# A change to a kernel

A Trainium2 kernel in raw Bass. Each change is traced through the code before it is run; then its result is given, and at the end why.

## The inputs

From the reference program:

~~~python
D_MODEL = 1024
BATCH = 1
SEQ = 256
DEPTH = 2
N_MEM = 256
RMS_EPS = 1e-6
MAX_POS_OFFSET = 1024
MASK_VALUE = -1e30
SSM_GROUPS = 32
SSM_GROUP_CH = 16
SSM_WIDTH = SSM_GROUPS * SSM_GROUP_CH
SSM_STATE = 64
MLA_HEADS = 8
MLA_Q_RANK = 512
MLA_KV_RANK = 256
MLA_NOPE = 64
MLA_ROPE = 32
MLA_V = 64
MLA_WIDTH = MLA_HEADS * MLA_V
ROPE_THETA = 10000.0
Q_BLOCK = 128
HG_HEADS = 4
HG_DK = 128
HG_DV = 128
HG_WIDTH = HG_HEADS * HG_DK
HG_CHUNK = 64
X_HEADS = 4
X_HEAD_DIM = 128
X_WIDTH = X_HEADS * X_HEAD_DIM
D_FF = -(-(8 * D_MODEL) // (3 * 256)) * 256
N_BRANCH = 3
IN_SPLITS = [SSM_WIDTH, MLA_Q_RANK, MLA_KV_RANK, MLA_ROPE,
             HG_HEADS * HG_DK, HG_HEADS * HG_DK, HG_HEADS * HG_DV, HG_HEADS * HG_DV,
             N_BRANCH * D_MODEL]
D_IN = sum(IN_SPLITS)
HEAD_DIM = 64
SWA_Q_HEADS = 8
SWA_KV_HEADS = 2
WINDOW = 128
BLOCK = 128
DIFF_HEADS = 4
DIFF_QK_DIM = 64
DIFF_V_DIM = 2 * DIFF_QK_DIM
D_FF_2 = ((8 * D_MODEL // 3 + 127) // 128) * 128
EPS = 1e-6
def setup_inputs(seed=0):
    out = dict(first_inputs(seed))
    for name, value in second_inputs(seed + 1).items():
        if name != "x":
            out[name + "_2"] = value
    return out
def setup_inputs(seed=0):
    import zlib
    import numpy as np
    out = dict(_drawn_inputs(seed))
    spreads = {}
    factors = {'ssm_lam_re': 8.0,
     'ssm_lam_im': 2.754,
     'ssm_b_re': 3.882,
     'ssm_b_im': 3.739,
     'ssm_c_re': 3.892,
     'ssm_c_im': 3.839,
     'ssm_log_step': 2.934,
     'mla_q_norm': 6.066,
     'norm_cross': 5.526,
     'norm_mem': 2.714,
     'qn_a_2': 8.0,
     'kn_a_2': 8.0,
     'sink_2': 8.0,
     'qn_b_2': 5.236,
     'kn_b_2': 5.571,
     'lk2_2': 3.676,
     'subln_2': 3.592,
     'g_ffn_2': 3.082,
     'conv_b_2': 4.446}
    for name, (base, spread) in spreads.items():
        noise = np.random.default_rng([zlib.crc32(name.encode()), seed]).standard_normal(out[name].shape)
        drawn = base * np.exp(spread * noise) if base else spread * noise
        out[name] = __import__('jax').numpy.asarray(drawn.astype(out[name].dtype))
    for name, factor in factors.items():
        out[name] = (out[name] * factor).astype(out[name].dtype)
    return out
~~~

## The kernel

This version passes the check below. Parts that the changes do not touch are left out, as marked.

~~~python
import itertools
from contextlib import ExitStack
import numpy as np
import concourse.bass as bass
from concourse import mybir
ALU = mybir.AluOpType
ACT = mybir.ActivationFunctionType
F32 = mybir.dt.float32
F32R = mybir.dt.float32r
I32 = mybir.dt.int32
U8 = mybir.dt.uint8
AX_X = mybir.AxisListType.X
P = 128
S = 256
TT = S // P
DM = 1024
KT = DM // P
# ... lines 18 to 23 left out
HEADS = 8
# ... lines 25 to 37 left out
RSLOTS = 4
HSLOTS = 3
# ... lines 40 to 42 left out
def build(nc, T, out):
    with ExitStack() as ctx:
# ... lines 45 to 52 left out
        XN = sb("XN", [P, TT, DM])
        HTH = nc.alloc_sbuf_tensor_at("HTH", [P, KT, S], F32R, offset=ht_at)
        HTF = nc.alloc_sbuf_tensor_at("HTF", [P, KT, S], F32, offset=ht_at)
        HTL = nc.alloc_sbuf_tensor_at("HTL", [P, KT, S], F32R, offset=htl_at)
        HTLF = nc.alloc_sbuf_tensor_at("HTLF", [P, KT, S], F32, offset=htl_at)
        A = sb("A", [P, 6144])
# ... lines 59 to 67 left out
        OT = nc.alloc_sbuf_tensor_at("OT", [P, 8, S], F32, offset=ot_at)
        OTR = nc.alloc_sbuf_tensor_at("OTR", [P, 8, S], F32R, offset=ot_at)
# ... lines 70 to 72 left out
        W = sb("W", [P, RSLOTS, WCOLS])
        WH = sb("WH", [P, HSLOTS, WCOLS], F32R)
        WL = sb("WL", [P, HSLOTS, WCOLS], F32R)
        IDENT = sb("IDENT", [P, P])
# ... lines 77 to 118 left out
        sem = Sems()
        flat = lambda t: t[:, :, :].rearrange("p a b -> p (a b)")
        aff = A[:, 0:FT * S].rearrange("p (f t) -> p f t", t=S)
        gates = A[:, :].rearrange("p (t n) -> p t n", t=TT)
# ... lines 123 to 147 left out
        merged = XN
        oHG = (OTR[:, 0:4, :], OTR[:, 4:8, :])
# ... lines 150 to 152 left out
        oML = OT[:, 4:8, :]
# ... lines 154 to 170 left out
        for name, rows in R1_ROWS:
# ... lines 172 to 181 left out
        bank_order = [(0, 0), (1, 0), (0, 1), (1, 1)]
# ... lines 183 to 205 left out
        split_before = {}
        chunk_before = {}
# ... lines 208 to 210 left out
        def ahead(name):
            upto = split_before[name]
            while (upto < len(splits) and upto < split_before[name] + AHEAD
                   and splits[upto][0] < chunk_before[name] + RSLOTS):
                upto += 1
            return upto
        def wait_full(eng, name, split_to=None):
            b, n = group[name]
            if split_to:
                split_to(ahead(name))
            eng.wait_ge(sem[f"bank_full{b}"], n)
        def bank(name):
            return banks[group[name][0]]
# ... lines 224 to 226 left out
        all_maps = [(tag, l, h) for l in range(DEPTH) for tag, n in (("mla", HEADS), ("cross", XH)) for h in range(n)]
        all_maps += [("a2", l, i) for l in range(DEPTH) for i in range(SWQ + 2 * DFH)]
        map_at = {m: n + 1 for n, m in enumerate(all_maps)}
        with_probs = [m for m in all_maps if m[0] != "a2" or m[2] >= SWQ and m[2] % 2 == 1]
        probs_at = {m: n + 1 for n, m in enumerate(with_probs)}
# ... lines 232 to 247 left out
        def _(pe):
# ... lines 249 to 252 left out
            def begin(*name):
                while done["n"] % BANKS in unfinished:
                    done["n"] += 1
                b = done["n"] % BANKS
                done["n"] += 1
                use = uses[b] = uses.get(b, 0) + 1
                unfinished.add(b)
                assert name not in group, name
                group[name] = (b, use)
                if use > 1:
                    pe.wait_ge(sem[f"bank_free{b}"], use - 1)
                return banks[b]
            def end(ins, *name):
                split_before[name] = len(splits)
                chunk_before[name] = len(chunks)
                unfinished.discard(group[name][0])
                ins.then_inc(sem[f"bank_full{group[name][0]}"], 1)
            def freed(*name):
                wait_freed(pe, name)
            def chunk(name, srcs, k, cols, low="dve"):
                n = len(chunks)
                chunks.append((name, srcs, k, cols))
                if low is None:
                    pe.wait_ge(sem[f"w_full{n % RSLOTS}"], raw_full(n))
                    return n, W[:, n % RSLOTS, 0:k * cols].rearrange("p (k n) -> p k n", k=k)
                m = len(splits)
                splits.append((n, low))
                split_of[n] = m
                s, v = low_done(m)
                pe.wait_ge(sem[s], v)
                chunk_release[n] = (s, v)
                return n, [w[:, m % HSLOTS, 0:k * cols].rearrange("p (k n) -> p k n", k=k) for w in (WH, WL)]
# ... lines 285 to 289 left out
            def release_with(n, gname):
                released(n, f"bank_full{group[gname][0]}", group[gname][1])
            def release(n, ins):
                s = f"w_used{n % RSLOTS}"
                open_at[s] = open_at.get(s, 0) + 1
                ins.then_inc(sem[s], 1)
                released(n, s, open_at[s])
            def rows(name, l, k0, k, c0, cols):
                w = T[name][l]
                return [w[k0 * P:(k0 + k) * P, c0:c0 + cols].rearrange("(k p) n -> p k n", p=P)]
            def product(out, a, b, at_a, at_b, start, stop):
                if not isinstance(a, (list, tuple)):
                    return pe.matmul(out, at_a(a), at_b(b), start=start, stop=stop, skip_group_check=True)
                for i, (x, y) in enumerate(((0, 0), (0, 1), (1, 0))):
                    m = pe.matmul(out, at_a(a[x]), at_b(b[y]), start=(start and i == 0), stop=(stop and i == 2),
                                  skip_group_check=True)
                return m
# ... lines 307 to 309 left out
            def token_steps(tag, wname, l, act, K, c0, cols, low="dve", kstep=2, halves=None):
                ps = [begin(*tag, tt) for tt in range(TT)]
                for k0 in range(0, K, kstep):
                    src, slot = act, lambda k: k
                    if halves and k0 // kstep % 2:
                        n, w = chunk(tag, rows(wname, l, k0, kstep, c0, cols), kstep, cols, "both")
                        src, slot = halves, half_slot
                    else:
                        n, w = chunk(tag, rows(wname, l, k0, kstep, c0, cols), kstep, cols, low)
                    need_rows(act, k0 + kstep)
                    for tt in range(TT):
                        for k in range(kstep):
                            m = product(ps[tt][:, 0:cols], src, w,
                                        lambda a: a[:, slot(k0 + k), tt * P:tt * P + P], lambda b: b[:, k, :],
                                        k0 + k == 0, k0 + k == K - 1)
                        if k0 + kstep == K:
                            end(m, *tag, tt)
                    if k0 + kstep == K:
                        release_with(n, (*tag, TT - 1))
                    else:
                        release(n, m)
                    yield
# ... lines 332 to 340 stand in the diff
                        for h in range(2):
                            m = product(ps[tt, h][:, :], act, w,
                                        lambda a: a[:, at + k, tt * P:tt * P + P],
                                        lambda b: b[:, 0, h * 512:h * 512 + 512], k == 0, k == K - 1)
                            if k == K - 1:
                                end(m, *tag, tt, h)
                    if k == K - 1:
                        release_with(n, (*tag, 1, 1))
# ... lines 349 to 363 stand in the diff
                            chunk_seen(k)
                            ready(k)
                        m = product(ps[tt, h][:, :], act, ws[k][1], lambda a: a[:, slot(k), tt * P:tt * P + P],
                                    lambda b: b[:, 0, h * 512:h * 512 + 512], k == 0, k == K - 1)
                        if (tt, h) == bank_order[-1] and k == K - 2:
                            release(ws[k][0], m)
                    end(m, *tag, tt, h)
                release_with(ws[K - 1][0], (*tag, *bank_order[-1]))
                yield
            def raw_T(n, j, tag):
                for tt in range(TT) if tag else ():
                    freed(*tag, tt, j // 2)
                ps = begin("hT", n, j)
                for k in range(2):
                    for tt in range(TT):
                        m = pe.transpose(ps[:, k * S + tt * P:k * S + tt * P + P],
                                         X[:, tt, (2 * j + k) * P:(2 * j + k) * P + P], IDENT[:, :])
                end(m, "hT", n, j)
            def token_row(n):
                pe.wait_ge(sem["rstd"], n + 1)
                ps = begin("rb", n)
                for tt in range(TT):
# ... lines 386 to 405 stand in the diff
            def feature_steps(tag, wname, l, act, K, c0, tiles, low="dve", kstep=2, extra=0):
                cols = tiles * P + extra
                ps = [begin(*tag, j) for j in range((tiles + 1) // 2)]
                if extra:
                    kr = begin(*tag, "kr")
                for k0 in range(0, K, kstep):
                    n, w = chunk(tag, rows(wname, l, k0, kstep, c0, cols), kstep, cols, low)
                    need_rows(act, k0 + kstep)
                    last = k0 + kstep == K
                    for j in range(tiles):
                        for k in range(kstep):
                            m = product(ps[j // 2][:, (j % 2) * S:(j % 2) * S + S], w, act,
                                        lambda a: a[:, k, j * P:j * P + P], lambda b: b[:, k0 + k, :],
                                        k0 + k == 0 and j % 2 == 0, k0 + k == K - 1)
                        if last and (j % 2 == 1 or j == tiles - 1):
                            end(m, *tag, j // 2)
                    if extra:
                        for tt in range(TT):
                            for k in range(kstep):
                                m = product(kr[:, tt * extra:(tt + 1) * extra], act, w,
                                            lambda a: a[:, k0 + k, tt * P:tt * P + P],
                                            lambda b: b[:, k, tiles * P:cols],
                                            k0 + k == 0 and tt == 0, k0 + k == K - 1)
                        if last:
                            end(m, *tag, "kr")
                    if last:
                        release_with(n, (*tag, "kr" if extra else (tiles - 1) // 2))
                    else:
                        release(n, m)
                    yield
            def norm_T(n, rows=XN):
                for j in range(KT // 2):
# ... lines 438 to 440 left out
                    ps = begin("hT", n, j)
                    for k in range(2):
                        for tt in range(TT):
                            m = pe.transpose(ps[:, k * S + tt * P:k * S + tt * P + P],
                                             rows[:, tt, (2 * j + k) * P:(2 * j + k) * P + P], IDENT[:, :])
                    end(m, "hT", n, j)
# ... lines 447 to 449 left out
            def need_rows(act, k):
                while any(act is t for t in (HT, *whole.values())) and fresh and k > fresh[0][1]:
                    freed(*fresh.pop(0)[0])
            HT = (HTH, HTL)
            def scores(tag, m, qT, kT):
                ps = begin(tag, "s", m)
# ... lines 456 to 458 left out
                end(ins, tag, "s", m)
            def probs_T(tag, m):
                ps = begin(tag, "t", m)
                for kt in range(TT):
                    for tt in range(TT):
                        ins = pe.transpose(ps[:, kt * S + tt * P:kt * S + tt * P + P],
                                           p_buf(tag, m[1])[:, tt, kt * P:kt * P + P], IDENT[:, :])
                end(ins, tag, "t", m)
            def parameters():
                pe.wait_ge(sem["params"], 16 * N_PARAMS)
                pe.wait_ge(sem["ls_rows"], 1)
                ps = begin("par")
                pe.transpose(ps[:, 0:NR1], R1[0:NR1, :], IDENT[0:NR1, 0:NR1])
                pe.transpose(ps[:, C3:CLS], R3[0:4 * PAIRS + KT, :], IDENT[0:4 * PAIRS + KT, 0:4 * PAIRS + KT])
                m = pe.transpose(ps[:, CLS:CLS + 32], LSB, IDENT[0:32, 0:32])
                end(m, "par")
            pe.wait_ge(sem["mix_rows"], 16)
            pe.wait_ge(sem["consts"], 1)
            ps = begin("par0")
            m = pe.transpose(ps[:, 0:16], R1[0:16, :], IDENT[0:16, 0:16])
            end(m, "par0")
            def ssm_b(l):
                pe.wait_ge(sem["ssm_rows"], 16 * 12 * (l + 1))
                for c in range(2):
                    ps = begin("bT", l, c)
                    for q in range(4):
                        m = pe.transpose(ps[:, q * P:q * P + P], brow[c][:, 4 * q:4 * q + 4, :].rearrange("p a b -> p (a b)"),
                                         IDENT[:, :])
                    end(m, "bT", l, c)
            def ssm_c(l):
                for c in range(2):
                    ps = begin("cT", l, c)
                    for q in range(4):
                        m = pe.transpose(ps[:, q * P:q * P + P], crow[c][:, q, :, :].rearrange("p a b -> p (a b)"),
                                         IDENT[:, :])
                    end(m, "cT", l, c)
            def ssm_in(l, q):
# ... lines 496 to 499 left out
                for j in range(4):
                    ps = begin("bu", l, q, j)
# ... lines 502 to 505 left out
                    end(m, "bu", l, q, j)
            def ssm_out(l, q):
                pe.wait_ge(sem["ct_ready"], 2 * (l + 1))
                pe.wait_ge(sem["states"], 4 * l + q + 1)
                ps = begin("y", l, q)
# ... lines 511 to 514 left out
                end(m, "y", l, q)
# ... lines 516 to 535 left out
            def to_T(tag, src, tiles, wait=None):
                if wait:
                    pe.wait_ge(*wait)
                for j in range((tiles + 1) // 2):
                    ps = begin(*tag, j)
                    for k in range(min(2, tiles - 2 * j)):
                        for tt in range(TT):
                            m = pe.transpose(ps[:, k * S + tt * P:k * S + tt * P + P], src(tt, 2 * j + k), IDENT[:, :])
                    end(m, *tag, j)
            nrm = 0
            for l in range(DEPTH):
# ... lines 547 to 557 left out
                def ssm_u(*qs):
                    src = HTLF
                    ws = {}
                    for half in range(2):
                        for q in qs:
                            if half == 0:
                                begin("u", l, q)
                                cols = T["w_in"][l][:, q * P:q * P + P].rearrange("(k p) n -> p k n", p=P)
# ... lines 566 to 604 left out
                if l == 0:
                    ssm_b(0)
                    pe.wait_ge(sem["params_later"], 16 * N_LATER)
                    ps = begin("par2")
                    for c in range(DEPTH):
                        m = pe.transpose(ps[:, c * NR2:(c + 1) * NR2], R2[c][0:NR2, :], IDENT[0:NR2, 0:NR2])
                    end(m, "par2")
# ... lines 612 to 637 left out
                token_out(("uq", l, 0), "mla_w_uq", l, qlT, 4, 0, 512, low=None)
                latent_sums()
                token_out(("uq", l, 1), "mla_w_uq", l, qlT, 4, 512, 256, low=None)
                if l == 0:
                    ssm_out(l, 2)
                for h in range(2):
                    token_out(("ukv", l, h), "mla_w_ukv", l, kvlT, 2, h * 512, 512, low=None)
# ... lines 645 to 647 left out
                for n in range(2):
                    if l == 0 and n == 1:
                        ssm_out(l, 3)
                    token_out(("gate", l, n), "w_in", l, HTF, KT, 3360 + 512 * n, 512, low=None, halves=mix_half)
                level(l, 0)
                for n in range(2, 6):
                    token_out(("gate", l, n), "w_in", l, HTF, KT, 3360 + 512 * n, 512, low=None, halves=mix_half)
# ... lines 655 to 657 left out
                def glu(h):
                    token_out(("glu", l, h, 1), "ssm_w_glu", l, UT, 4, DM + h * 512, 512, low=None, halves=glu_half)
                    token_out(("glu", l, h, 0), "ssm_w_glu", l, UT, 4, h * 512, 512, low=None, halves=glu_half)
                def mla_in(which, tok):
                    for j in range(HEADS // 2):
                        ps = begin(which, l, j)
                        for k in range(2):
                            for tt in range(TT):
                                m = pe.transpose(ps[0:QD, k * S + tt * P:k * S + tt * P + P],
                                                 tok[:, tt, (2 * j + k) * QD:(2 * j + k) * QD + QD], IDENT[:, :])
                        end(m, which, l, j)
# ... lines 669 to 679 left out
                for tt in range(TT):
                    ps = begin("ho", l, tt)
# ... lines 682 to 687 left out
                    end(m, "ho", l, tt)
                mla_in("qT", qtok)
                glu(1)
                to_T(("hoT", l), lambda tt, h: HV[:, tt, h * P:h * P + P], 4, wait=(sem["ho_ready"], 2 * (l + 1)))
# ... lines 692 to 694 left out
                token_out_wide(("yh", l), "hg_w_o", l, oHG, 4, low="both")
                input_from("hT", nrm)
                nrm += 1
                feature_out(("ck", l), "x_w_kv", l, HT, KT, 0, 4, low="pool")
                token_out(("cv", l), "x_w_kv", l, HT, KT, 512, 512, low="pool")
                def mla_pv(h):
                    freed("mla", "t", (l, h))
                    if h % 2 == 0:
                        begin("mo", l, h // 2)
                    ps = bank(("mo", l, h // 2))
                    for kt in range(TT):
                        m = pe.matmul(ps[64 * (h % 2):64 * (h % 2) + 64, 0:S], vtok[:, kt, h * VD:h * VD + VD],
                                      PT[h % 2][:, kt, :], start=(kt == 0), stop=(kt == TT - 1), skip_group_check=True)
                    if h % 2 == 1:
                        end(m, "mo", l, h // 2)
                for h in range(HEADS + 3):
                    if h < HEADS:
                        freed("qT", l, h // 2)
                        freed("kT", l, h // 2)
                        scores("mla", (l, h), qTm[0:QD, h, :], kTm[0:QD, h, :])
                    if 2 <= h < HEADS + 2:
                        pe.wait_ge(sem["probs"], probs_at["mla", l, h - 2])
# ... lines 717 to 726 stand in the diff
                queries = feature_steps(("cq", l), "x_w_q", l, HT, KT, 0, 4)
                next(queries)
                for j in range(2, 4):
                    raw_T(nrm, j, ("wo", l))
                for _ in queries:
                    pass
                nrm += 1
                for j in range(2):
                    freed("ck", l, j)
                    freed("cq", l, j)
                    freed("cv", l, j)
                for h in range(XH + 3):
                    if h < XH:
                        scores("cross", (l, h), cqT[:, h, :], ckT[:, h, :])
# ... lines 741 to 743 left out
                    if h >= 3:
                        g = h - 3
                        freed("cross", "t", (l, g))
                        ps = begin("co", l, g)
# ... lines 748 to 750 left out
                        end(m, "co", l, g)
                    if h == XH + 1:
                        input_from("co", l, per=1, tiles=XH)
                        output = wide_steps(("xo", l), "x_w_o", l, HT, 4, low="pool", after=nrm, at=4)
# ... lines 755 to 758 left out
                def ffn(tag, wup, wdown, l, n, before, after):
                    input_from("hT", n)
                    for j in range(FT // 2):
# ... lines 762 to 764 left out
                        ps = [begin(tag, l, 2 * j + i) for i in range(2)]
                        for k0 in range(0, KT, 2):
                            srcs = [T[wup][l][k0 * P:(k0 + 2) * P, half * DFF + 2 * j * P:half * DFF + 2 * (j + 1) * P]
                                    .rearrange("(k p) n -> p k n", p=P) for half in range(2)]
                            c, w = chunk((tag, l, j), srcs, 2, 512)
                            need_rows(HT, k0 + 2)
                            for i in range(2):
                                for half in range(2):
                                    for k in range(2):
                                        c0 = half * 256 + i * P
                                        m = product(ps[i][:, half * S:half * S + S], w, HT,
                                                    lambda a: a[:, k, c0:c0 + P], lambda b: b[:, k0 + k, :],
                                                    k0 + k == 0 and half == 0, k0 + k == KT - 1)
                                if k0 + 2 == KT:
                                    end(m, tag, l, 2 * j + i)
                            if k0 + 2 == KT:
                                release_with(c, (tag, l, 2 * j + 1))
                            else:
                                release(c, m)
                            if (j, k0) == (0, 0):
                                raw_T(n, 2, before)
                                raw_T(n, 3, before)
                            if (j, k0) == (0, KT - 2):
                                token_row(n)
                    ps = {(tt, h): begin(tag + "d", l, tt, h) for tt in range(TT) for h in range(2)}
# ... lines 790 to 794 left out
                    for k in range(FT if after is None else FT - 2):
                        c, w = chunk((tag + "d", l), rows(wdown, l, k, 1, 0, DM), 1, DM)
                        seen(k)
                        low_ready(k)
                        for tt in range(TT):
                            for h in range(2):
                                m = product(ps[tt, h][:, :], inner if k < 4 else HT, w,
                                            lambda a: a[:, k % KT, tt * P:tt * P + P],
                                            lambda b: b[:, 0, h * 512:h * 512 + 512], k == 0, k == FT - 1)
                                if k == FT - 1:
                                    end(m, tag + "d", l, tt, h)
                        if k == FT - 1:
                            release_with(c, (tag + "d", l, 1, 1))
                        else:
                            release(c, m)
                    if after is not None:
                        for _ in last_two((tag + "d", l), wdown, l, HT, FT, ps, after, "dve", lambda k: k % KT,
# ... lines 812 to 816 left out
            for l in range(DEPTH):
# ... lines 818 to 822 left out
                def qk_T(unit, js):
                    pe.wait_ge(sem["roped2"], NU * l + unit + 1)
                    for j in js:
                        ps = begin("qk2", l, j)
                        for k in range(2):
                            for tt in range(TT):
                                m = pe.transpose(ps[:, k * S + tt * P:k * S + tt * P + P], srcs[2 * j + k](tt), IDENT[:, :])
                        end(m, "qk2", l, j)
                def proj(j, kstep=2):
                    return token_steps(("p2", l, j), "w_in_2", l, HT2, KT, 512 * j, 512 if j < 4 else 256, low=None,
                                       kstep=kstep)
                def window_scores(h):
                    r = 64 * (h % 2)
                    ps = begin("a2", "s", (l, h))
# ... lines 837 to 960 left out
        def low_parts(eng, who, done, upto):
            for m in range(done[0], min(upto, len(splits))):
                n, low = splits[m]
                if low == who:
                    width = chunks[n][2] * chunks[n][3]
# ... lines 966 to 1037 left out
        def _(pool):
            count = [0]
            def link(ins):
                count[0] += 1
                ins.then_inc(sem["pool_chain"], 1)
                pool.wait_ge(sem["pool_chain"], count[0])
            def signal(ins, name, value):
                ins.then_inc(sem[name], 1)
                pool.wait_ge(sem[name], value)
# ... lines 1047 to 1096 left out
            def both_parts(m):
                n, _ = splits[m]
                width = chunks[n][2] * chunks[n][3]
# ... lines 1100 to 1103 left out
                high, low, raw = WH[:, m % HSLOTS, 0:width], WL[:, m % HSLOTS, 0:width], W[:, n % RSLOTS, 0:width]
# ... lines 1105 to 1107 left out
            def split_to(upto):
                for m in range(lows[0], min(upto, len(splits))):
                    if splits[m][1] == "both":
                        both_parts(m)
                        lows[0] = m + 1
                    else:
                        low_parts(pool, "pool", lows, m + 1)
            def halves_of(dst, src, *ks):
                pair = lambda t, k: t[:, k:k + 2, :].rearrange("p a b -> p (a b)")
                for k in ks:
                    high, low = pair(dst[0], half_slot(k)), pair(dst[1], half_slot(k))
# ... lines 1119 to 1184 left out
        def _(act):
            count = [0]
            def link(ins):
                count[0] += 1
                ins.then_inc(sem["act_chain"], 1)
                act.wait_ge(sem["act_chain"], count[0])
            def signal(ins, name, value):
                ins.then_inc(sem[name], 1)
                act.wait_ge(sem[name], value)
            def free_after(ins, *name):
                b, n = group[name]
                ins.then_inc(sem[f"bank_free{b}"], 1)
                act.wait_ge(sem[f"bank_free{b}"], n)
# ... lines 1198 to 1203 left out
            def split_to(upto):
                for m in range(highs[0], min(upto, len(splits))):
                    n, who = splits[m]
                    if who == "both":
                        continue
                    width = chunks[n][2] * chunks[n][3]
                    act.wait_ge(sem[f"w_full{n % RSLOTS}"], raw_full(n))
                    if m >= HSLOTS:
                        s, v = split_release[m - HSLOTS]
                        act.wait_ge(sem[s], v)
                    signal(copy(WH[:, m % HSLOTS, 0:width], W[:, n % RSLOTS, 0:width]), "high", high_done(m))
                highs[0] = max(highs[0], upto)
            def full(*name):
                wait_full(act, name, split_to)
# ... lines 1218 to 1255 left out
            def norm_rows(n, src, dst=XN):
                split_to(ahead(("hT", n, 0)) - 1)
                act.wait_ge(sem["rstd"], n + 1)
                for h in range(2):
                    cols = slice(512 * h, 512 * h + 512)
# ... lines 1261 to 1273 left out
            def evict(dst, *name, width=512, func=ACT.Copy, scale=1.0, split=True):
                wait_full(act, name, split_to if split else None)
                free_after(act.activation(dst, bank(name)[:, 0:width], func, scale=scale), *name)
# ... lines 1277 to 1324 left out
            def high_of(k, n, *name, at=0, dst=HTH):
                split_to(max(split_before[name], ahead(name) - 1))
                wait_full(act, name)
                highs_done[0] += 1
                signal(copy(dst[:, at + k:at + k + n, :].rearrange("p a b -> p (a b)"), bank(name)[:, 0:n * S]),
                       "in_high", highs_done[0])
# ... lines 1331 to 1381 left out
            for l in range(DEPTH):
# ... lines 1383 to 1416 left out
                def take_hg():
                    for tt in range(TT):
                        evict(HG[:, tt, :], "hg", l, tt, func=ACT.Silu)
                if l == 0:
                    evict(RB, "rb", mix_norm, width=S)
                for q in range(2):
                    tables(l, q)
                if l:
                    evict(RB, "rb", mix_norm, width=S)
# ... lines 1426 to 1429 left out
                if l == 0:
                    ssm_weights(0)
                    evict(PAR[:, C2:C3], "par2", width=DEPTH * NR2)
                    take_bu(l, 0)
                    take_bu(l, 1)
                for j in range(2):
                    evict(two(HK, j), "hf", l, j, func=ACT.Sigmoid)
                for j in range(2):
                    evict(two(HQ, j), "hq", l, j, func=ACT.Silu)
# ... lines 1439 to 1450 left out
                evict(HSSQ[:, 0, 0:4], "lssq", l, width=4)
                act.wait_ge(sem["lat_rstd"], l + 1)
                for part, width in ((0, 512), (1, 256)):
                    for tt in range(TT):
                        evict(qtok[:, tt, part * 512:part * 512 + width], "uq", l, part, tt, width=width,
                              scale=HRSTD[:, 0, tt:tt + 1])
                for half in range(2):
                    for tt in range(TT):
                        name = ("ukv", l, half, tt)
                        full(*name)
# ... lines 1461 to 1464 left out
                        free_after(copy(vt, ps[:, :, NOPE:P], HRSTD[:, 0, 2 + tt:3 + tt]), *name)
                if l == 0:
                    setup_rest()
                def level_exps(i):
                    m = P if i == 8 else LEVELS[i - 1]
                    act.wait_ge(sem["level_diff"], 8 * l + i)
                    if i >= 3:
                        full("lev", l, i - 2, 1)
# ... lines 1473 to 1476 left out
                def gate(n):
                    for tt in range(TT):
                        evict(gates[:, tt, n * 512:n * 512 + 512], "gate", l, n, tt, func=ACT.Sigmoid)
                if l == 1:
                    for tt in range(TT):
                        for h in range(2):
                            full("ffd", l - 1, tt, h)
# ... lines 1484 to 1495 left out
                def glu_gate(h):
                    for tt in range(TT):
                        if 4 * l + 2 * h + tt >= 2:
                            act.wait_ge(sem["glu_used"], 4 * l + 2 * h + tt - 1)
                        evict(PB[:, 1024 + 512 * tt:1536 + 512 * tt], "glu", l, h, 1, tt, func=ACT.Sigmoid)
                def take_T(which, dst):
                    for j in range(HEADS // 2):
                        full(which, l, j)
                        free_after(copy(dst[0:QD, 2 * j:2 * j + 2, :].rearrange("p a b -> p (a b)"),
# ... lines 1505 to 1507 left out
                evict(hA2.rearrange("p a b -> p (a b)"), "lev", l, 8, 0)
                for tt in range(TT):
                    full("ho", l, tt)
# ... lines 1511 to 1514 left out
                act.wait_ge(sem["mem_rows"], 16 * (l + 1))
                norm_sums(nrm, memX, memSq)
                norm_rows(nrm, memX, memX)
                for j in range(2):
                    high_of(2 * j, 2, "hoT", l, j, dst=oHG[0])
                norm_cols(nrm, "norm_mem", l)
                nrm += 1
                for j in range(2):
                    evict(two(ckT, j), "ck", l, j)
                for tt in range(TT):
                    evict(cv[:, tt, :], "cv", l, tt)
                for h in range(HEADS + 3):
                    if h < HEADS:
                        exps("mla", (l, h), h)
# ... lines 1529 to 1535 stand in the diff
                nrm += 1
                for j in range(2):
                    evict(two(cqT, j), "cq", l, j, scale=P ** -0.5)
                for h in range(XH + 3):
                    if h < XH:
                        exps("cross", (l, h), h)
                    if 2 <= h < XH + 2:
                        take_PT("cross", (l, h - 2), h - 2)
                    if h >= 3:
                        high_of(h - 3, 1, "co", l, h - 3, at=4)
                norm_in(nrm, "norm_ffn", l, ("xo", l))
                evict(RB, "rb", nrm, width=S)
                nrm += 1
                for f in range(FT):
                    if (l, f) == (0, 6):
                        ssm_weights(1)
                    split_to(ahead(("ff", l, f)))
# ... lines 1553 to 1557 left out
            split_to(split_before["ffd", DEPTH - 1, 1, 1])
# ... lines 1559 to 1565 left out
            link(copy(IDENTR[:, :], IDENT[:, :]))
# ... lines 1567 to 1569 left out
            for l in range(DEPTH):
                if l:
                    own_gain = lambda k: gain("g_attn_2", l, k, KT)
                    split_to(split_before["f2d", l - 1, 1, 1])
# ... lines 1574 to 1577 left out
                else:
                    for tt in range(TT):
                        act.wait_ge(sem["x_final"], tt + 1)
                        ins = act.activation(PB[:, 1024 * tt:1024 * tt + 1024], X[:, tt, :], ACT.Square, scale=DM ** -0.5,
# ... lines 1582 to 1586 left out
                def take_proj(j):
                    for tt in range(TT):
                        width = 512 if j < 4 else 256
# ... lines 1590 to 1596 left out
                        evict(proj2[:, tt, 512 * j:512 * j + width], "p2", l, j, tt, width=width,
                              scale=roots[:, tt:tt + 1], split=False)
                def take_qk(*js):
                    for j in js:
                        evict(two(qkT, j), "qk2", l, j, split=False)
                def out_squares(g):
                    full("do", l, g)
# ... lines 1604 to 1632 left out
                out_base = split_before["p2", l, 4, TT - 1]
                split_to(out_base + 2)
                for j in range(2):
                    high_of(2 * j, 2, "yaT", l, j)
# ... lines 1637 to 1670 left out
        def _(dve):
            count = [0]
            def link(ins):
                count[0] += 1
                ins.then_inc(sem["dve_chain"], 1)
                dve.wait_ge(sem["dve_chain"], count[0])
            def signal(ins, name, value):
                ins.then_inc(sem[name], 1)
                dve.wait_ge(sem[name], value)
            def free_after(ins, *name):
                b, n = group[name]
                ins.then_inc(sem[f"bank_free{b}"], 1)
                dve.wait_ge(sem[f"bank_free{b}"], n)
            lows = [0]
            def split_to(upto):
                low_parts(dve, "dve", lows, upto)
            def full(*name):
                wait_full(dve, name, split_to)
# ... lines 1689 to 1692 left out
            def norm_rows(n, src, dst=XN):
                dve.wait_ge(sem["rstd"], n + 1)
                for h in range(2):
                    cols = slice(512 * h, 512 * h + 512)
# ... lines 1697 to 1772 left out
            def low_of(k, n, *name, at=0, dst=(HTH, HTL)):
                lows_done[0] += 1
                part = lambda t: t[:, at + k:at + k + n, :].rearrange("p a b -> p (a b)")
                split_to(max(split_before[name], ahead(name) - 1))
                dve.wait_ge(sem["in_high"], lows_done[0])
                free_after(tt_(part(dst[1]), bank(name)[:, 0:n * S], part(dst[0]).bitcast(F32), ALU.subtract), *name)
# ... lines 1779 to 1822 left out
            def normalize(tag, m, i):
                if tag == "cross":
                    wait_freed(dve, (tag, "s", m))
                else:
                    dve.wait_ge(sem["exps"], HEADS * m[0] + i + 1)
# ... lines 1828 to 1917 left out
            def ssm_weights(l, steps=range(3)):
# ... lines 1919 to 1924 left out
                for g in range(2):
                    if g + 1 not in steps:
                        continue
                    rows = slice(64 * g, 64 * g + 64)
# ... lines 1929 to 1967 left out
            for l in range(DEPTH):
# ... lines 1969 to 2048 left out
                def level_take(i):
                    for b in range(TT):
                        full("lev", l, i, b)
# ... lines 2052 to 2054 left out
                        free_after(ins, "lev", l, i, b)
                def rope(tt):
# ... lines 2057 to 2062 left out
                    for v, o, nh in ((q, NOPE, HEADS), (kr, 0, 1)):
# ... lines 2064 to 2074 left out
                    signal(dve.tensor_copy(ktok[:, tt, :].rearrange("p (h c) -> p h c", c=QD)[:, :, NOPE:QD],
                                           kr.broadcast_to([P, HEADS, ROPE])), "mla_roped", 2 * l + tt + 1)
# ... lines 2077 to 2089 left out
                for q in range(4):
                    full("y", l, q)
                def glu_out(h):
                    for tt in range(TT):
                        cols = slice(h * 512, h * 512 + 512)
                        wait_freed(dve, ("glu", l, h, 1, tt))
                        name = ("glu", l, h, 0, tt)
                        full(*name)
                        free_after(tt_(merged[:, tt, cols], bank(name)[:, :], PB[:, 1024 + 512 * tt:1536 + 512 * tt], ALU.mult), *name)
                        signal(tt_(merged[:, tt, cols], merged[:, tt, cols], gates[:, tt, cols], ALU.mult),
# ... lines 2100 to 2108 left out
                                           AX_X, ALU.add))
                link(ts_(HSSQ[:, 0, 8:16], HSSQ[:, 0, 8:16], 1.0 / P, EPS, ALU.mult, ALU.add))
                link(rsqrt(HRSTD[:, 0, 8:16], HSSQ[:, 0, 8:16], SMALL[:, 32:40], SMALL[:, 40:48].bitcast(I32)))
                for tt in range(TT):
                    o = HV[:, tt, :].rearrange("p (h e) -> p h e", h=HGH)
                    r = HRSTD[:, 0, 8 + 4 * tt:12 + 4 * tt].rearrange("p (h o) -> p h o", o=1).broadcast_to([P, HGH, P])
                    full("ho", l, 1)
                    free_after(tt_(o, bank(("ho", l, tt))[:, :].rearrange("p (h e) -> p h e", h=HGH), r, ALU.mult),
                               "ho", l, tt)
                    signal(tt_(HV[:, tt, :], HV[:, tt, :], HG[:, tt, :], ALU.mult), "ho_ready", 2 * l + tt + 1)
                glu_out(1)
                norm_rows(nrm, memX, memX)
                for j in range(2):
                    low_of(2 * j, 2, "hoT", l, j, dst=oHG)
# ... lines 2123 to 2146 stand in the diff
                add_halves(nrm, "norm_cross", l, ("wo", l))
                nrm += 1
                dve.wait_ge(sem["rstd"], nrm)
                for h in range(XH + 3):
                    if h < XH:
                        row_max("cross", (l, h), h, P ** -0.5, None)
                    if 1 <= h < XH + 1:
                        normalize("cross", (l, h - 1), h - 1)
                    if h >= 3:
                        low_of(h - 3, 1, "co", l, h - 3, at=4)
                add_halves(nrm, "norm_ffn", l, ("xo", l))
                split_to(ahead(("ff", l, 0)))
                wait_freed(dve, ("rb", nrm))
                nrm += 1
                def ff_mul(f):
                    dve.wait_ge(sem["ffn_gate"], FT * l + f + 1)
                    free_after(tt_(aff[:, f, :], aff[:, f, :], bank(("ff", l, f))[:, S:2 * S], ALU.mult), "ff", l, f)
# ... lines 2164 to 2176 left out
            for tt in range(TT):
                ins = stt(X[:, tt, :], X[:, tt, :], RSTD[:, nrm, tt:tt + 1], M[:, 0:DM], ALU.mult, ALU.mult)
# ... lines 2179 to 2187 left out
            for l in range(DEPTH):
# ... lines 2189 to 2191 left out
                for c, (trig, half) in enumerate(((0, 0), (0, 1), (1, 0), (1, 1))):
# ... lines 2193 to 2235 left out
                def window_norm():
# ... lines 2237 to 2240 left out
                    for tt in range(TT):
                        full("so", l, tt)
                        r = SUM[:, 0:SWQ, tt:tt + 1].broadcast_to([P, SWQ, HD])
                        free_after(tt_(yat[:, tt, :].rearrange("p (h d) -> p h d", d=HD),
# ... lines 2245 to 2338 left out
~~~

## The check

Each version is built for the chip and then run in the instruction-level simulator with its race detector on. The run must end, and the outputs must be finite and agree with the reference within bounds. A version can fail by a data race, a semaphore race, a deadlock, NaN or inf, wrong values, a read of memory that it has not written, or a refusal by the build. The simulator fills memory that was never written with NaN and refuses most reads of bytes that still belong to an earlier tile. The race detector takes semaphore waits and drains, with what follows from them, as order. Queue order serves between TensorE's matmuls and transposes, except in the row-tile case below; on another engine it does not order a compute instruction's write after an earlier compute instruction's read, whatever the distance. It also counts as data races, when nothing orders them, two engines on one PSUM bank and 32-partition quadrant, reads included; two matmuls from different row tiles of one tiling mode into one bank and quadrant; and two Pool instructions in which different Q7 cores both read or both write the same 16 partitions, the cores being counted from each operand's start partition. A wait on an engine's compute instruction covers its earlier compute instructions. Most reads of SBUF or PSUM bytes last written under another tensor's name are refused, padding included.

## Change 1, to the kernel above

~~~diff
--- before.py
+++ after.py
@@ -332,9 +332,10 @@
             def token_out_wide(*args, **how):
                 for _ in wide_steps(*args, **how):
                     pass
-            def wide_steps(tag, wname, l, act, K, low="dve", after=None, at=0):
+            def wide_steps(tag, wname, l, act, K, low="dve", after=None, at=0, between=None):
                 ps = {(tt, h): begin(*tag, tt, h) for tt in range(TT) for h in range(2)}
-                for k in range(K if after is None else K - 2):
+                by_bank = after is not None or between is not None
+                for k in range(K - 2 if by_bank else K):
                     n, w = chunk(tag, rows(wname, l, k, 1, 0, DM), 1, DM, low)
                     need_rows(act, k + 1)
                     for tt in range(TT):
@@ -349,15 +350,18 @@
                     else:
                         release(n, m)
                     yield
-                if after is not None:
+                if by_bank:
                     yield from last_two(tag, wname, l, act, K, ps, after, low, lambda k: at + k,
-                                        lambda k: need_rows(act, k + 1))
-            def last_two(tag, wname, l, act, K, ps, n, low, slot, ready, chunk_seen=lambda k: None):
+                                        lambda k: need_rows(act, k + 1), between=between)
+            def last_two(tag, wname, l, act, K, ps, n, low, slot, ready, chunk_seen=lambda k: None, between=None):
                 ws = {}
                 for tt, h in bank_order:
                     if (tt, h) == bank_order[-1]:
-                        raw_T(n, 0, tag)
-                        raw_T(n, 1, tag)
+                        if between:
+                            between()
+                        else:
+                            raw_T(n, 0, tag)
+                            raw_T(n, 1, tag)
                     for k in (K - 2, K - 1):
                         if k not in ws:
                             ws[k] = chunk(tag, rows(wname, l, k, 1, 0, DM), 1, DM, low)
@@ -386,20 +390,6 @@
                     m = pe.matmul(ps[:, tt * P:tt * P + P], RSTD[:, n, tt:tt + 1].broadcast_to([P, P]), IDENT[:, :], start=(tt == 0),
                                   stop=(tt == TT - 1), skip_group_check=True)
                 end(m, "rb", n)
-            def token_out_by_bank(tag, wname, l, act, K):
-                ws = [chunk(tag, rows(wname, l, k, 1, 0, DM), 1, DM, None) for k in range(K)]
-                for tt in range(TT):
-                    for h in range(2):
-                        ps = begin(*tag, tt, h)
-                        for k in range(K):
-                            n, w = ws[k]
-                            m = product(ps[:, :], act, w, lambda a: a[:, k, tt * P:tt * P + P],
-                                        lambda b: b[:, 0, h * 512:h * 512 + 512], k == 0, k == K - 1)
-                            if (tt, h) == (1, 1) and k < K - 1:
-                                release(n, m)
-                        end(m, *tag, tt, h)
-                        chunk_before[*tag, tt, h] -= K
-                release_with(ws[-1][0], (*tag, 1, 1))
             def feature_out(*args, **how):
                 for _ in feature_steps(*args, **how):
                     pass
@@ -717,10 +707,23 @@
                         probs_T("mla", (l, h - 2))
                     if h >= 3:
                         mla_pv(h - 3)
+                def merge_T(j):
+                    ps = begin("mg", l, j)
+                    for k in range(2):
+                        for tt in range(TT):
+                            m = pe.transpose(ps[:, k * S + tt * P:k * S + tt * P + P],
+                                             merged[:, tt, (2 * j + k) * P:(2 * j + k) * P + P], IDENT[:, :])
+                    end(m, "mg", l, j)
+                def first_merge():
+                    pe.wait_ge(sem["merged"], 4 * l + 2)
+                    merge_T(0)
+                    merge_T(1)
                 for j in range(HEADS // 2):
                     freed("mo", l, j)
-                token_out_by_bank(("ym", l), "mla_w_o", l, oML, 4)
-                to_T(("mg", l), lambda tt, k: merged[:, tt, k * P:k * P + P], KT, wait=(sem["merged"], 4 * (l + 1)))
+                token_out_wide(("ym", l), "mla_w_o", l, oHG, 4, between=first_merge)
+                pe.wait_ge(sem["merged"], 4 * (l + 1))
+                merge_T(2)
+                merge_T(3)
                 input_from("mg", l)
                 token_out_wide(("wo", l), "w_out", l, HT, KT, after=nrm)
                 input_from("hT", nrm)
@@ -1529,7 +1532,8 @@
                     if 2 <= h < HEADS + 2:
                         take_PT("mla", (l, h - 2), h - 2)
                     if h >= 4 and h % 2 == 0:
-                        evict(oML[:, (h - 4) // 2, :], "mo", l, (h - 4) // 2, width=S)
+                        high_of((h - 4) // 2, 1, "mo", l, (h - 4) // 2, dst=oHG[0])
+                split_to(split_before["ym", l, *bank_order[-1]])
                 for j in range(4):
                     high_of(2 * j, 2, "mg", l, j)
                 norm_in(nrm, "norm_cross", l, ("wo", l))
@@ -2123,24 +2127,26 @@
                 norm_cols(nrm, "norm_mem", l)
                 nrm += 1
                 def add_branch(tag, n):
-                    for tt in range(TT):
-                        for h in range(2):
-                            name = (tag, l, tt, h)
-                            cols = slice(h * 512, h * 512 + 512)
-                            g = gates[:, tt, n * DM + h * 512:n * DM + h * 512 + 512]
-                            full(*name)
-                            free_after(tt_(g, g, bank(name)[:, :], ALU.mult), *name)
-                            ins = tt_(merged[:, tt, cols], merged[:, tt, cols], g, ALU.add)
-                            if tag == "ym":
-                                signal(ins, "merged", 4 * l + 2 * tt + h + 1)
-                            else:
-                                link(ins)
+                    for i, (tt, h) in enumerate(bank_order):
+                        name = (tag, l, tt, h)
+                        cols = slice(h * 512, h * 512 + 512)
+                        g = gates[:, tt, n * DM + h * 512:n * DM + h * 512 + 512]
+                        split_to(split_before[name] if tag == "ym" else ahead(name))
+                        wait_full(dve, name)
+                        free_after(tt_(g, g, bank(name)[:, :], ALU.mult), *name)
+                        ins = tt_(merged[:, tt, cols], merged[:, tt, cols], g, ALU.add)
+                        if tag == "ym":
+                            signal(ins, "merged", 4 * l + i + 1)
+                        else:
+                            link(ins)
                 add_branch("yh", 2)
-                for h in range(HEADS + 1):
+                for h in range(HEADS + 3):
                     if h < HEADS:
                         row_max("mla", (l, h), h, QD ** -0.5, MASK[:, :, :])
-                    if h >= 1:
+                    if 1 <= h < HEADS + 1:
                         normalize("mla", (l, h - 1), h - 1)
+                    if h >= 4 and h % 2 == 0:
+                        low_of((h - 4) // 2, 1, "mo", l, (h - 4) // 2, dst=oHG)
                 add_branch("ym", 1)
                 for j in range(4):
                     low_of(2 * j, 2, "mg", l, j)
~~~

### Trace

1. Hunks in order.
- `wide_steps` gains `between`; with it set, the loop stops at K-2 and `last_two` does the rest.
- `last_two` calls `between()` in place of two `raw_T` before the last bank, (1,1).
- `token_out_by_bank` (raw fp32 weights, `low=None`) is removed.
- PE: `ym` becomes a wide, split product on `oHG`. `merge_T`/`first_merge` replace `to_T(("mg", l), …)`, waiting on `merged` at 4l+2 and then 4(l+1).
- ACT: `evict(oML…)` becomes `high_of(…, dst=oHG[0])`, and a `split_to` for `ym` is added.
- DVE: `add_branch` walks `bank_order`, `ym` uses `split_before` instead of `ahead`, and the mla loop runs to `HEADS + 3` with `low_of` into `oHG`.

2. Loop indices of `ym`, K=4. The first loop runs k=0,1, starting all four banks at k=0. `last_two` then runs (0,0), (1,0), (0,1), (1,1) over k=2,3. Chunks 2 and 3 are created at (0,0), `release(ws[2])` comes at (1,1) with k=2, and `release_with` takes bank (1,1). Each bank gets k=0..3 once. `slot` is `at + k` = k, matching `mo` j written to row j. `between` is the last keyword, so the ffn call's positional arguments are unmoved.

3. Which columns may be transposed at `merged` >= 4l+2? `bank_order` starts (0,0),(1,0), so DVE's `signal(ins, "merged", 4 * l + i + 1)` reaches 4l+2 when h=0 is done for both tt. `merge_T(0)` and `merge_T(1)` read columns 0..511, which is h=0 exactly. DVE then writes columns 512..1023, disjoint from them. `merge_T(2)` and `merge_T(3)` follow the wait for 4l+4. The data agree.

4. The new buffer use. Before: `mo` went to `OT` rows 4..7 under the name OT. Now the halves go to `OTR` rows 0..3 and 4..7, read by PE under OTR, and `low_of` reads `part(dst[0]).bitcast(F32)` of the same tensor, so no name is crossed on these lines. Can `high_of` overwrite halves that `yh` still reads? ACT waits for `mo` full, which PE signals after all `yh` matmuls; that covers them. DVE writes the low half after `in_high`, so it follows too. PE reads after `freed("mo", l, j)`, now given by `low_of`'s `free_after`, which itself follows ACT's copy.
Whether another tensor shares OT rows 0..3 during the mla loop is decided by lines left out.

5. Counts of `in_high`. ACT order is `hoT` 0,1; `mo` 0..3; `mg` 0..3. DVE order is `hoT`, `mo`, `mg` likewise. Both raise their counters by one per call, and the waits match.

6. The mla loop by hand. `mo` j ends in PE trip h=2j+4; both engines take it at h=4,6,8,10.
- Trip 4: DVE has done `row_max` 4 and `normalize` 3 before waiting. ACT needs maximum 4 and transposed probabilities 2, and PE needs `probs` 2: all produced earlier.
- Trip 8: DVE does `normalize` 7 before its `low_of`, so ACT's trip 9 has its input.
- Trip 10: only PE `mla_pv(7)` is awaited.
No circle.

7. Do the new splits lock during that loop? Let sb be the split number of `ym` chunk 0 and n0 its chunk number. DVE `row_max` calling `full` would split up to `ahead`, needing ACT's highs. ACT already reached the same `ahead` in `evict(cv…)`, whose groups have split_before sb and chunk_before n0. With AHEAD 3 this covers sb..sb+2, needing slots of the last three `cv` splits, released when `cv` ends. With AHEAD 4, sb+3 would need `ym` chunk 0 released, which needs `mo`: a deadlock. AHEAD's line is left out.

8. That question can be settled by the cross section. There, evicts of `cq` precede four `xo` splits (`low="pool"`) whose inputs come from `co` in the same way, and ACT takes highs for them. AHEAD 4 would make ACT wait for `xo` chunk 0 before writing `co`. The kernel before the change runs through that, so AHEAD is at most 3 and step 7 closes.

9. The tail of `ym`. ACT's added `split_to(split_before["ym", l, *bank_order[-1]])` covers sb+3, waiting only on release of `ym` chunk 0. DVE `split_to(split_before[name])` is also sb+4 for bank (0,0), so it does not wait for the release of chunk 2. PE finishes (0,0) and (1,0), DVE signals 4l+2, and PE passes `first_merge`.
ACT at `mg` 0 uses `ahead - 1`, at most sb+6 exclusive, so split sb+5 waits for release of sb+2. PE gives that in bank (1,1), after `merge_T(1)` is issued, and needs nothing from ACT for it. DVE finishes `ym` (1,1) without the `wo` splits, and PE gets 4l+4. `mg` 2 and 3 then go ahead.

10. Banks for `mg`. With eight banks the sequence at the end is mo2, t6, t7, mo3, four ym, mg0..3. So mg0..mg3 reuse mo2, t6, t7 and mo3, all freed before `ym` begins: `freed("mo", …)` covers the `mo` ones, and the `t` banks were emptied into PT earlier. No `ym` bank must be freed first.

11. `add_branch("yh")` in the new order: all four `yh` banks end at k=3 with the same split_before, so consuming (1,0) second changes nothing but order. `split_to(ahead(name)); wait_full` equals the old `full`.

12. Operands. `ym` uses F32R weights and F32R activations like `yh`; `rows("mla_w_o", l, k, 1, 0, DM)` gives 1024 columns, as for `hg_w_o`. Products are 512 wide, within the one-bank limit the Trainium skill's PSUM page gives. DVE `low_of` takes one PSUM and one SBUF input, within that page's limit of one PSUM tensor input. ACT and DVE read one `mo` bank in turn, ordered by `in_high`, so there is no bank conflict.

13. Weighing. No printed line leads to a fault. The riskiest access is ACT's new write to `oHG[0]` rows 0..3, closed against `yh` by the wait for `mo` full; an unseen alias of those rows remains. The closest deadlock is ACT's wait for release of sb+2 at `mg` 0, closed by `release(ws[k][0], m)`, which does not depend on ACT. The forecast is a pass.

Verdict before the run: it passes the check (chance of passing: 77 in 100).

### Result

The version passed the check. It also gave the right result on a Trainium2 chip.

## Why change 1 passed

A near version deadlocked:

~~~text
DeadlockException: Deadlock detected!
simulate(): machine quiescent with 8 timeline(s) still parked — deadlock:
  Core 0: DVE waits for ACT, ACT waits for PE, PE waits for DVE.
  Core 0: DVE is stuck at I-17188 (TensorTensor, kernel.py:972): high (Sem158) is 13 and must be >= 14. ACT I-12946 (Activation, kernel.py:1201) would add 1, but comes 8 instructions after I-12933, where ACT is stuck; 322 more instructions would add to it.
  Core 0: ACT is stuck at I-12933 (Activation, kernel.py:1201): bank_full6 (Sem116) is 17 and must be >= 18. PE I-1404 (Matmult, kernel.py:714) would add 1, but comes 4 instructions after I-1400, where PE is stuck; 55 more instructions would add to it.
[cut]
~~~

From that version to this one:

~~~diff
--- before.py
+++ after.py
@@ -2132,5 +2132,6 @@
                         cols = slice(h * 512, h * 512 + 512)
                         g = gates[:, tt, n * DM + h * 512:n * DM + h * 512 + 512]
-                        full(*name)
+                        split_to(split_before[name] if tag == "ym" else ahead(name))
+                        wait_full(dve, name)
                         free_after(tt_(g, g, bank(name)[:, :], ALU.mult), *name)
                         ins = tt_(merged[:, tt, cols], merged[:, tt, cols], g, ALU.add)
~~~

The place most easily broken is `add_branch("ym", 1)` on DVE. `first_merge` makes PE wait for `merged` at 4l+2, which DVE raises between `ym` banks, so DVE must not first need anything ACT does after `mg` 0. The line that ensures this is `split_to(split_before[name] if tag == "ym" else ahead(name))`. All four `ym` banks share one `split_before`, the count after the four `ym` chunks, and ACT reaches that count without `mg` through `split_to(split_before["ym", l, *bank_order[-1]])`.

The near version had `full(*name)`, which splits up to `ahead(name)`, into the `wo` chunks. ACT's `high_of` for `mg` stops at `ahead(name) - 1`, then waits for the `mg` bank. DVE therefore wanted one high more than ACT had made: `high` is 13 and must be 14. ACT is stuck at I-12933 on `bank_full6`, due from PE I-1404; PE waits for DVE. The message puts I-1404 at kernel.py:714, which by the diff's line numbers is the transpose in `merge_T`, so ACT is stuck at an `mg` copy. All four `ym` banks have the same `ahead`, so DVE stopped at the first of them, before raising `merged`; the copy is therefore that of `mg` 0, and PE's stop at I-1400 is the `merged` wait in `first_merge`. The message shows the rule: an engine's later increments cannot come while it is stuck at an earlier wait.

The trace in hindsight. The forecast was right. Step 9 decided it: DVE's `split_to(split_before[name])` stops at sb+4 from bank (0,0) on, short of the `wo` splits, and the loss of that at (0,0) gives the near version's deadlock. Step 13 is false about the closest deadlock: it put forward ACT's wait for the release of sb+2 at `mg` 0 and passed over DVE's lookahead, where the near version stopped. In that run ACT stood at the `mg` bank wait although PE, stuck in `first_merge`, had not yet released sb+2, so ACT does not take split sb+5 before `mg` 0; step 9's sb+6 is only an upper bound. Step 7 rested on left-out lines (`AHEAD`, the body of `row_max`), and step 8 only bounded `AHEAD` by the earlier passing run. Step 10 took eight banks without a printed `BANKS`. The pass settles, for the simulator, step 4's doubt about an alias of rows 0..3 and the lookahead doubt of step 7; the right result on the chip was reported separately.

To carry over. When a consumer engine must signal a producer in the middle of a product, check how far its weight-split lookahead runs: it must not need a split that another engine makes only after waiting for the producer's next result.
